# Input-load semaphores of the first stage (modulation and RG-LRU): how the conditioning vector, bias and position tables signal their arrival

A Trainium2 kernel in raw Bass, reviewed for correctness before it was run.

## The reference

~~~python
import math
import jax
import jax.numpy as jnp
from jax import lax
import numpy as np
D_MODEL = 1024
BATCH = 1
SEQ = 128
DEPTH = 1
DEC_BATCH = 1
DEC_SEQ = 1024
PAST_LEN = 128
GRID_W = 64
GLA_HEADS = 4
GLA_KEY = D_MODEL // 2
GLA_VAL = D_MODEL
GLA_DK = GLA_KEY // GLA_HEADS
GLA_DV = GLA_VAL // GLA_HEADS
GATE_RANK = 16
GLA_TAU = 16.0
GLA_CHUNK = 64
S5_WIDTH = D_MODEL
S5_GROUP = 16
S5_GROUPS = S5_WIDTH // S5_GROUP
S5_STATE = 64
S5_CHUNK = 128
LRU_WIDTH = 3 * D_MODEL // 2
LRU_BLOCK = 128
LRU_BLOCKS = LRU_WIDTH // LRU_BLOCK
LRU_CONV = 4
LRU_C = 8.0
MLP_HIDDEN = 4 * D_MODEL
ALPHA = (2.0 * DEPTH) ** 0.25
BETA = (8.0 * DEPTH) ** -0.25
IN_WIDTHS = (GLA_KEY, GLA_KEY, GLA_VAL, GLA_VAL, 2 * GATE_RANK, S5_WIDTH, LRU_WIDTH, LRU_WIDTH, 3 * D_MODEL)
IN_COLS = sum(IN_WIDTHS)
kernel_name = "hybrid_gla_s5_rglru_flow_step"
F32 = jnp.float32
def _flip(z):
    return jnp.flip(z, axis=1)
def _in_splits():
    return tuple(int(i) for i in np.cumsum(IN_WIDTHS)[:-1])
def layer_norm(x, g, b, eps=1e-5):
    xf = x.astype(F32)
    mu = jnp.mean(xf, axis=-1, keepdims=True)
    var = jnp.mean(jnp.square(xf - mu), axis=-1, keepdims=True)
    y = (xf - mu) * lax.rsqrt(var + eps)
    return (y * g.astype(F32) + b.astype(F32)).astype(x.dtype)
def grid_pos_embed(n_tokens, dim):
    rows = n_tokens // GRID_W
    quarter = dim // 4
    omega = 1.0 / (10000.0 ** (jnp.arange(quarter, dtype=F32) / quarter))
    r = jnp.arange(rows, dtype=F32)[:, None, None] * omega
    cl = jnp.arange(GRID_W, dtype=F32)[None, :, None] * omega
    shape = (rows, GRID_W, quarter)
    emb = jnp.concatenate([jnp.broadcast_to(jnp.sin(r), shape), jnp.broadcast_to(jnp.cos(r), shape),
                           jnp.broadcast_to(jnp.sin(cl), shape), jnp.broadcast_to(jnp.cos(cl), shape)], axis=-1)
    return emb.reshape(rows * GRID_W, dim)
def gla_scan(q, k, v, log_a, s0):
    bsz, T, H, DK = q.shape
    DV = v.shape[-1]
    n = T // GLA_CHUNK
    def chunks(z):
        return z.reshape(bsz, n, GLA_CHUNK, H, z.shape[-1])
    q, k, v, log_a = chunks(q), chunks(k), chunks(v), chunks(log_a)
    cum = jnp.cumsum(log_a, axis=2)
    last = cum[:, :, -1:]
    q_dec = q * jnp.exp(cum)
    k_inv = k * jnp.exp(-cum)
    k_end = k * jnp.exp(last - cum)
    mask = jnp.tril(jnp.ones((GLA_CHUNK, GLA_CHUNK), dtype=bool))
    scores = jnp.where(mask, jnp.einsum("bnthk,bnshk->bnhts", q_dec, k_inv), 0.0)
    o_intra = jnp.einsum("bnhts,bnshv->bnthv", scores, v)
    upd = jnp.einsum("bnshk,bnshv->nbhkv", k_end, v)
    decay = jnp.exp(jnp.moveaxis(last[:, :, 0], 1, 0))
    def step(S, inp):
        d, u = inp
        return d[..., None] * S + u, S
    s_fin, s_start = lax.scan(step, s0, (decay, upd))
    o_inter = jnp.einsum("bnthk,nbhkv->bnthv", q_dec, s_start)
    return (o_intra + o_inter).reshape(bsz, T, H, DV), s_fin
def _complex_combine(e1, e2):
    a1r, a1i, b1r, b1i = e1
    a2r, a2i, b2r, b2i = e2
    return (a2r * a1r - a2i * a1i, a2r * a1i + a2i * a1r,
            a2r * b1r - a2i * b1i + b2r, a2r * b1i + a2i * b1r + b2i)
def _real_combine(e1, e2):
    return (e1[0] * e2[0], e2[0] * e1[1] + e2[1])
def s5_scan(u, lam_re, lam_im, log_step, b_re, b_im, c_re, c_im, s_re0, s_im0):
    bsz, T, G, I = u.shape
    n = T // S5_CHUNK
    step = jnp.exp(log_step)[:, None]
    mag = jnp.exp(lam_re * step)
    ang = lam_im * step
    ab_re, ab_im = mag * jnp.cos(ang), mag * jnp.sin(ang)
    den = jnp.square(lam_re) + jnp.square(lam_im)
    nr = ab_re - 1.0
    f_re = (nr * lam_re + ab_im * lam_im) / den
    f_im = (ab_im * lam_re - nr * lam_im) / den
    bb_re = f_re[..., None] * b_re - f_im[..., None] * b_im
    bb_im = f_re[..., None] * b_im + f_im[..., None] * b_re
    u_chunks = jnp.moveaxis(u.reshape(bsz, n, S5_CHUNK, G, I), 1, 0)
    def chunk_step(carry, u_c):
        s_re, s_im = carry
        x_re = jnp.einsum("bcgi,gpi->bcgp", u_c, bb_re)
        x_im = jnp.einsum("bcgi,gpi->bcgp", u_c, bb_im)
        x_re = x_re.at[:, 0].add(ab_re * s_re - ab_im * s_im)
        x_im = x_im.at[:, 0].add(ab_re * s_im + ab_im * s_re)
        a_re = jnp.broadcast_to(ab_re, x_re.shape)
        a_im = jnp.broadcast_to(ab_im, x_im.shape)
        _, _, h_re, h_im = lax.associative_scan(_complex_combine, (a_re, a_im, x_re, x_im), axis=1)
        y = jnp.einsum("bcgp,gip->bcgi", h_re, c_re) - jnp.einsum("bcgp,gip->bcgi", h_im, c_im)
        return (h_re[:, -1], h_im[:, -1]), y
    (s_re, s_im), ys = lax.scan(chunk_step, (s_re0, s_im0), u_chunks)
    return jnp.moveaxis(ys, 0, 1).reshape(bsz, T, G, I), s_re, s_im
def rglru_scan(x, gate_a, gate_i, lam, h0):
    log_a = -LRU_C * jax.nn.softplus(-lam) * jax.nn.sigmoid(gate_a)
    a = jnp.exp(log_a)
    b = jnp.sqrt(-jnp.expm1(2.0 * log_a)) * (jax.nn.sigmoid(gate_i) * x)
    b = b.at[:, 0].add(a[:, 0] * h0)
    _, h = lax.associative_scan(_real_combine, (a, b), axis=1)
    return h, h[:, -1]
def centred_depthwise_conv(x, w, bias):
    T = x.shape[1]
    left = LRU_CONV // 2
    right = LRU_CONV - 1 - left
    xp = jnp.pad(x, ((0, 0), (left, right), (0, 0)))
    return bias + sum(w[j] * xp[:, j:j + T] for j in range(LRU_CONV))
def mixer(h, lw, init):
    gla0, s5re0, s5im0, lru0 = [s.astype(F32) for s in init]
    bsz, T, _ = h.shape
    dt = h.dtype
    proj = h @ lw["w_in"]
    q, k, v, r, glr, u, lx, ly, gates = jnp.split(proj, _in_splits(), axis=-1)
    qh = q.astype(F32).reshape(bsz, T, GLA_HEADS, GLA_DK) * (GLA_DK ** -0.5)
    kh = k.astype(F32).reshape(bsz, T, GLA_HEADS, GLA_DK)
    vh = v.astype(F32).reshape(bsz, T, GLA_HEADS, GLA_DV)
    logits = jnp.einsum("bter,erk->btek", glr.astype(F32).reshape(bsz, T, 2, GATE_RANK),
                        lw["gla_w_gate"].astype(F32)) + lw["gla_b_gate"].astype(F32)
    log_a = (jax.nn.log_sigmoid(logits) / GLA_TAU).reshape(bsz, T, 2, GLA_HEADS, GLA_DK)
    o_f, sg_f = gla_scan(qh, kh, vh, log_a[:, :, 0], gla0[:, 0])
    o_b, sg_b = gla_scan(_flip(qh), _flip(kh), _flip(vh), _flip(log_a[:, :, 1]), gla0[:, 1])
    o = o_f + _flip(o_b)
    mu = jnp.mean(o, axis=-1, keepdims=True)
    var = jnp.mean(jnp.square(o - mu), axis=-1, keepdims=True)
    on = ((o - mu) * lax.rsqrt(var + 1e-5)).reshape(bsz, T, GLA_VAL)
    y_gla = (on * lw["gla_norm_g"].astype(F32) * jax.nn.silu(r.astype(F32))).astype(dt)
    uf = u.astype(F32)
    ug = uf.reshape(bsz, T, S5_GROUPS, S5_GROUP)
    s5p = [lw[nm].astype(F32) for nm in ("s5_b_re", "s5_b_im", "s5_c_re", "s5_c_im")]
    lam_re = lw["s5_lam_re"].astype(F32)
    lam_im = lw["s5_lam_im"].astype(F32)
    log_step = lw["s5_log_step"].astype(F32)
    ys_f, sr_f, si_f = s5_scan(ug, lam_re[0], lam_im[0], log_step[0], *s5p, s5re0[:, 0], s5im0[:, 0])
    ys_b, sr_b, si_b = s5_scan(_flip(ug), lam_re[1], lam_im[1], log_step[1], *s5p, s5re0[:, 1], s5im0[:, 1])
    ys = (ys_f + _flip(ys_b)).reshape(bsz, T, S5_WIDTH) + lw["s5_d"].astype(F32) * uf
    ys = jax.nn.gelu(ys).astype(dt)
    y_s5 = ys * jax.nn.sigmoid(ys @ lw["s5_w_glu"])
    xc = centred_depthwise_conv(lx, lw["lru_conv_w"], lw["lru_conv_b"]).astype(F32)
    xb = xc.reshape(bsz, T, LRU_BLOCKS, LRU_BLOCK)
    ga = jnp.einsum("btnc,encd->btend", xb, lw["lru_w_a"].astype(F32)).reshape(bsz, T, 2, LRU_WIDTH) \
        + lw["lru_b_a"].astype(F32)
    gi = jnp.einsum("btnc,encd->btend", xb, lw["lru_w_i"].astype(F32)).reshape(bsz, T, 2, LRU_WIDTH) \
        + lw["lru_b_i"].astype(F32)
    lam = lw["lru_lam"].astype(F32)
    hf, lf = rglru_scan(xc, ga[:, :, 0], gi[:, :, 0], lam[0], lru0[:, 0])
    hb, lb = rglru_scan(_flip(xc), _flip(ga[:, :, 1]), _flip(gi[:, :, 1]), lam[1], lru0[:, 1])
    y_lru = ((hf + _flip(hb)) * jax.nn.gelu(ly.astype(F32))).astype(dt)
    g_gla, g_s5, g_lru = jnp.split(jax.nn.sigmoid(gates), 3, axis=-1)
    merged = (g_gla * (y_gla @ lw["w_br_gla"]) + g_s5 * (y_s5 @ lw["w_br_s5"])
              + g_lru * (y_lru @ lw["w_br_lru"]))
    out = merged @ lw["w_out"]
    finals = (jnp.stack([sg_f, sg_b], axis=1), jnp.stack([sr_f, sr_b], axis=1),
              jnp.stack([si_f, si_b], axis=1), jnp.stack([lf, lb], axis=1))
    return out, finals
def trunk_layer(x, mod, lw, init):
    shift1, scale1, gate1, shift2, scale2, gate2 = jnp.split(mod[:, None, :], 6, axis=-1)
    mix, finals = mixer(x * (1 + scale1) + shift1, lw, init)
    x = layer_norm(ALPHA * x + gate1 * mix, lw["ln1_g"], lw["ln1_b"])
    hid = jnp.square(jax.nn.relu((x * (1 + scale2) + shift2) @ lw["w_mlp_in"]))
    x = layer_norm(ALPHA * x + gate2 * (hid @ lw["w_mlp_out"]), lw["ln2_g"], lw["ln2_b"])
    return x, finals
def setup_inputs(seed: int = 0) -> dict:
    key = jax.random.key(seed)
    ks = iter(jax.random.split(key, 64))
    L, D = DEPTH, D_MODEL
    def nrm(shape, scale):
        return scale * jax.random.normal(next(ks), shape, F32)
    def unif(shape, lo, hi):
        return jax.random.uniform(next(ks), shape, F32, lo, hi)
    lru_a8 = unif((L, 2, LRU_WIDTH), 0.9, 0.999)
    lru_s = lru_a8 ** (1.0 / LRU_C)
    inp = {}
    inp["x_prompt"] = nrm((BATCH, SEQ, D), 1.0)
    inp["x_sample"] = nrm((DEC_BATCH, DEC_SEQ, D), 1.0)
    inp["state_gla"] = nrm((DEC_BATCH, L, 2, GLA_HEADS, GLA_DK, GLA_DV), 1.0)
    inp["state_s5_re"] = nrm((DEC_BATCH, L, 2, S5_GROUPS, S5_STATE), 0.1)
    inp["state_s5_im"] = nrm((DEC_BATCH, L, 2, S5_GROUPS, S5_STATE), 0.1)
    inp["state_lru"] = nrm((DEC_BATCH, L, 2, LRU_WIDTH), 0.5)
    inp["c"] = nrm((DEC_BATCH, D), 1.0)
    inp["c_ctx"] = nrm((D,), 1.0)
    inp["w_ada"] = nrm((L, D, 6 * D), 0.5 * D ** -0.5)
    inp["b_ada"] = nrm((L, 6 * D), 0.02)
    inp["w_in"] = nrm((L, D, IN_COLS), D ** -0.5)
    inp["gla_w_gate"] = nrm((L, 2, GATE_RANK, GLA_KEY), GATE_RANK ** -0.5)
    inp["gla_b_gate"] = nrm((L, 2, GLA_KEY), 0.1)
    inp["gla_norm_g"] = 1.0 + nrm((L, GLA_VAL), 0.02)
    inp["s5_lam_re"] = -0.5 + nrm((L, 2, S5_GROUPS, S5_STATE), 0.01)
    inp["s5_lam_im"] = jnp.pi * jnp.arange(S5_STATE, dtype=F32) + nrm((L, 2, S5_GROUPS, S5_STATE), 0.01)
    inp["s5_log_step"] = unif((L, 2, S5_GROUPS), math.log(0.001), math.log(0.1))
    inp["s5_b_re"] = nrm((L, S5_GROUPS, S5_STATE, S5_GROUP), (2 * S5_GROUP) ** -0.5)
    inp["s5_b_im"] = nrm((L, S5_GROUPS, S5_STATE, S5_GROUP), (2 * S5_GROUP) ** -0.5)
    inp["s5_c_re"] = nrm((L, S5_GROUPS, S5_GROUP, S5_STATE), S5_STATE ** -0.5)
    inp["s5_c_im"] = nrm((L, S5_GROUPS, S5_GROUP, S5_STATE), S5_STATE ** -0.5)
    inp["s5_d"] = nrm((L, S5_WIDTH), 1.0)
    inp["s5_w_glu"] = nrm((L, S5_WIDTH, S5_WIDTH), S5_WIDTH ** -0.5)
    inp["lru_conv_w"] = nrm((L, LRU_CONV, LRU_WIDTH), LRU_CONV ** -0.5)
    inp["lru_conv_b"] = nrm((L, LRU_WIDTH), 0.02)
    inp["lru_w_a"] = nrm((L, 2, LRU_BLOCKS, LRU_BLOCK, LRU_BLOCK), LRU_BLOCK ** -0.5)
    inp["lru_b_a"] = nrm((L, 2, LRU_WIDTH), 0.1)
    inp["lru_w_i"] = nrm((L, 2, LRU_BLOCKS, LRU_BLOCK, LRU_BLOCK), LRU_BLOCK ** -0.5)
    inp["lru_b_i"] = nrm((L, 2, LRU_WIDTH), 0.1)
    inp["lru_lam"] = jnp.log(lru_s) - jnp.log1p(-lru_s)
    inp["w_br_gla"] = nrm((L, GLA_VAL, D), GLA_VAL ** -0.5)
    inp["w_br_s5"] = nrm((L, S5_WIDTH, D), S5_WIDTH ** -0.5)
    inp["w_br_lru"] = nrm((L, LRU_WIDTH, D), LRU_WIDTH ** -0.5)
    inp["w_out"] = nrm((L, D, D), BETA * D ** -0.5)
    inp["ln1_g"] = 1.0 + nrm((L, D), 0.02)
    inp["ln1_b"] = nrm((L, D), 0.02)
    inp["ln2_g"] = 1.0 + nrm((L, D), 0.02)
    inp["ln2_b"] = nrm((L, D), 0.02)
    inp["w_mlp_in"] = nrm((L, D, MLP_HIDDEN), D ** -0.5)
    inp["w_mlp_out"] = nrm((L, MLP_HIDDEN, D), BETA * MLP_HIDDEN ** -0.5)
    return inp
def reference(x_prompt, x_sample, state_gla, state_s5_re, state_s5_im, state_lru, c, c_ctx,
              w_ada, b_ada, w_in, gla_w_gate, gla_b_gate, gla_norm_g,
              s5_lam_re, s5_lam_im, s5_log_step, s5_b_re, s5_b_im, s5_c_re, s5_c_im, s5_d, s5_w_glu,
              lru_conv_w, lru_conv_b, lru_w_a, lru_b_a, lru_w_i, lru_b_i, lru_lam,
              w_br_gla, w_br_s5, w_br_lru, w_out, ln1_g, ln1_b, ln2_g, ln2_b, w_mlp_in, w_mlp_out):
    bp = x_prompt.shape[0]
    xp = x_prompt
    xs = x_sample + grid_pos_embed(x_sample.shape[1], D_MODEL).astype(x_sample.dtype)
    silu_ctx = jax.nn.silu(c_ctx)[None]
    silu_c = jax.nn.silu(c)
    zero_init = (jnp.zeros((bp, 2, GLA_HEADS, GLA_DK, GLA_DV), F32),
                 jnp.zeros((bp, 2, S5_GROUPS, S5_STATE), F32),
                 jnp.zeros((bp, 2, S5_GROUPS, S5_STATE), F32),
                 jnp.zeros((bp, 2, LRU_WIDTH), F32))
    fin_gla, fin_s5_re, fin_s5_im, fin_lru = [], [], [], []
    for l in range(DEPTH):
        lw = {"w_in": w_in[l], "gla_w_gate": gla_w_gate[l], "gla_b_gate": gla_b_gate[l],
              "gla_norm_g": gla_norm_g[l], "s5_lam_re": s5_lam_re[l], "s5_lam_im": s5_lam_im[l],
              "s5_log_step": s5_log_step[l], "s5_b_re": s5_b_re[l], "s5_b_im": s5_b_im[l],
              "s5_c_re": s5_c_re[l], "s5_c_im": s5_c_im[l], "s5_d": s5_d[l], "s5_w_glu": s5_w_glu[l],
              "lru_conv_w": lru_conv_w[l], "lru_conv_b": lru_conv_b[l], "lru_w_a": lru_w_a[l],
              "lru_b_a": lru_b_a[l], "lru_w_i": lru_w_i[l], "lru_b_i": lru_b_i[l], "lru_lam": lru_lam[l],
              "w_br_gla": w_br_gla[l], "w_br_s5": w_br_s5[l], "w_br_lru": w_br_lru[l], "w_out": w_out[l],
              "ln1_g": ln1_g[l], "ln1_b": ln1_b[l], "ln2_g": ln2_g[l], "ln2_b": ln2_b[l],
              "w_mlp_in": w_mlp_in[l], "w_mlp_out": w_mlp_out[l]}
        mod_ctx = silu_ctx @ w_ada[l] + b_ada[l]
        xp, fin = trunk_layer(xp, mod_ctx, lw, zero_init)
        fin_gla.append(fin[0])
        fin_s5_re.append(fin[1])
        fin_s5_im.append(fin[2])
        fin_lru.append(fin[3])
        mod_lat = silu_c @ w_ada[l] + b_ada[l]
        cache_l = (state_gla[:, l], state_s5_re[:, l], state_s5_im[:, l], state_lru[:, l])
        xs, _ = trunk_layer(xs, mod_lat, lw, cache_l)
    sdt = x_prompt.dtype
    new_state_gla = jnp.stack(fin_gla, axis=1).astype(sdt)
    new_state_s5_re = jnp.stack(fin_s5_re, axis=1).astype(sdt)
    new_state_s5_im = jnp.stack(fin_s5_im, axis=1).astype(sdt)
    new_state_lru = jnp.stack(fin_lru, axis=1).astype(sdt)
    return (xp, xs, new_state_gla, new_state_s5_re, new_state_s5_im, new_state_lru)
_drawn_inputs = setup_inputs
def setup_inputs(seed=0):
    import zlib
    import numpy as np
    out = dict(_drawn_inputs(seed))
    spreads = {}
    factors = {'state_gla': 8.0,
     'state_s5_re': 41.122,
     'state_s5_im': 42.036,
     'state_lru': 17.913,
     'gla_norm_g': 159.267,
     's5_lam_re': 80.13,
     's5_c_re': 38.1,
     's5_c_im': 37.474,
     's5_w_glu': 21.71,
     'lru_b_a': 3.789,
     'ln1_g': 7.841,
     'ln1_b': 7.992,
     'ln2_g': 7.175,
     'ln2_b': 19.53,
     's5_d': 4.206,
     'w_br_s5': 2.811}
    for name, (base, spread) in spreads.items():
        noise = np.random.default_rng([zlib.crc32(name.encode()), seed]).standard_normal(out[name].shape)
        drawn = base * np.exp(spread * noise) if base else spread * noise
        out[name] = jnp.asarray(drawn.astype(out[name].dtype))
    for name, factor in factors.items():
        out[name] = (out[name] * factor).astype(out[name].dtype)
    return out
~~~

## The kernel before

This version failed with a semaphore race:

~~~text
SemaphoreRace: SP (I-64) increments semaphore 138:stage1_small_in from 16 to 32 and is not ordered after Activation (I-3130)'s wait for it >= 16, which can be met by SP (I-53) (incremented it to 16) and also by this update: on hardware the wait may pass after either.
~~~

Parts that the change does not touch are left out, as marked.

~~~python
from contextlib import ExitStack
import numpy as np
import concourse.bass as bass
from concourse import mybir
F32 = mybir.dt.float32
F32R = mybir.dt.float32r
I32 = mybir.dt.int32
ALU = mybir.AluOpType
ACT = mybir.ActivationFunctionType
P = 128
D = 1024
KD = D // P
TC = 128
TS = 1024
T = TC + TS
NB = 3
BW = T // NB
GRID_W = 64
ROWS = TS // GRID_W
ALPHA = 2.0 ** 0.25
LN_EPS = 1e-5
HEADS = 4
DK = 128
DV = 256
RANK = 16
GLA_TAU = 16.0
GCH = 64
NPAIR = T // P
LBLK = 12
CONV = 4
LRU_C = 8.0
NMOD1 = 2 * KD
NROW = KD - 1
LXW = T + 6
LXC = 2
LXS = TC + 5
XCW = LXW - CONV + 1
XCS = LXS - LXC
GROUPS = 64
S5P = 64
S5I = 16
SCH = 8
NCH = T // SCH
NCC = TC // SCH
NCS = TS // SCH
HID = 4 * D
HG = 4
NHG = HID // P // HG
UW = 1024
PROJ0 = 7
(PC_W, PC_B, PC_BA, PC_BI, PC_C, PC_H0, PC_NEG, PC_NEG2) = (0, 4, 5, 7, 9, 11, 13, 15)
NPC = 17
# ... lines 53 to 73 left out
class Core:
    def __init__(self, nc, ctx, dram):
        self.nc, self.ctx, self.dram = nc, ctx, dram
        self.zero = ctx.enter_context(nc.sbuf_tensor("zero", [P, 1], F32))[:, 0:1]
        self.psum = ctx.enter_context(nc.psum_tensor("bank", [P, 8 * 512], F32))
        self.bank = [self.psum[:, i * 512:(i + 1) * 512] for i in range(8)]
        self.stage, self.sems = 1, []
    def sem(self, name):
        self.sems.append(self.nc.alloc_semaphore(name=f"stage{self.stage}_{name}"))
# ... lines 83 to 87 left out
class Stream:
    def __init__(self, core, ctx, name, raw_width=UW):
        nc = core.nc
        self.core = core
        self.memory = ctx.enter_context(nc.sbuf_tensor(f"{name}_raw", [P, 2 * raw_width], F32))
        self.raw = [self.memory[:, s * raw_width:s * raw_width + UW] for s in range(2)]
        self.hi = [ctx.enter_context(nc.sbuf_tensor(f"{name}_hi{s}", [P, UW], F32R)) for s in range(2)]
        self.lo = [ctx.enter_context(nc.sbuf_tensor(f"{name}_lo{s}", [P, UW], F32R)) for s in range(2)]
        self.raw_in = [core.sem(f"{name}_raw_in{s}") for s in range(2)]
        self.hi_done = core.sem(f"{name}_hi_done")
        self.split_done = core.sem(f"{name}_split_done")
        self.proj_done = core.sem(f"{name}_proj_done")
# ... lines 100 to 108 left out
    def split(self, pool, u, par, q, groups_before, width=UW, used=None):
# ... lines 110 to 115 left out
        pool.tensor_tensor(self.hi[par][:, w], self.raw[par][:, w], self.core.zero.to_broadcast([P, width]),
                           ALU.add).then_inc(self.hi_done, 1)
        pool.wait_ge(self.hi_done, u + 1)
        pool.tensor_tensor(self.lo[par][:, w], self.raw[par][:, w], self.hi[par][:, w].bitcast(F32),
                           ALU.subtract).then_inc(self.split_done, 1)
    def split_hi(self, act, u, par, q, used):
        act.wait_ge(self.raw_in[par], 16 * q + 16)
        if used is not None:
            act.wait_ge(used[0], used[1])
        act.activation(self.hi[par][:], self.raw[par], ACT.Copy).then_inc(self.hi_done, 1)
    def split_lo(self, pool, u, par):
        pool.wait_ge(self.hi_done, u + 1)
        pool.tensor_tensor(self.lo[par][:], self.raw[par], self.hi[par][:].bitcast(F32),
                           ALU.subtract).then_inc(self.split_done, 1)
# ... lines 130 to 146 left out
def modulate_and_lru(core, hhi, hlo, mod):
    nc, dram = core.nc, core.dram
    with ExitStack() as ctx:
        ctx.callback(core.end_stage)
        def sb(name, shape, dt=F32):
            return ctx.enter_context(nc.sbuf_tensor(name, shape, dt))
        def sem(name):
            return core.sem(name)
        S = Stream(core, ctx, "lru")
        lw_raw = sb("lw_raw", [P, 4 * P])
        lw_hi = sb("lw_hi", [P, 4 * P], F32R)
        lw_lo = sb("lw_lo", [P, 4 * P], F32R)
        params = sb("lru_params", [P, LBLK, NPC])
        ada = [sb(f"ada{s}", [P, UW]) for s in range(NB)]
        bada = sb("bada", [P, 6 * KD])
        csilu = sb("csilu", [P, KD, 2])
        z = sb("lru_z", [P, LBLK, 2])
        s1 = sb("lru_s1", [P, LBLK, 2])
        s2 = sb("lru_s2", [P, LBLK, 2])
        acc = sb("lru_acc", [P, LBLK, 2])
        tiny = sb("lru_tiny", [P, 1])
        with ExitStack() as early:
            def tmp_sb(name, shape):
                return early.enter_context(nc.sbuf_tensor(name, shape, F32))
            x = tmp_sb("x", [P, KD, T])
            pos_r = tmp_sb("pos_r", [P, KD // 2, ROWS])
            pos_c = tmp_sb("pos_c", [P, KD // 2, GRID_W])
            crow = tmp_sb("crow", [P, 2, D])
            prod = tmp_sb("prod", [P, D])
            dot = tmp_sb("dot", [P, NROW, 2])
            wrow = [tmp_sb(f"wrow{s}", [P, D]) for s in range(5)]
            wcol = [tmp_sb(f"wcol{s}", [P, UW]) for s in range(4)]
            h = [tmp_sb(f"h{s}", [P, BW]) for s in range(4)]
        lx = sb("lx", [P, LXW])
        ly = [sb(f"ly{s}", [P, T]) for s in range(2)]
        xc = [sb(f"xc{s}", [P, XCW]) for s in range(2)]
        xc_hi = sb("xc_hi", [P, T], F32R)
        xc_lo = sb("xc_lo", [P, T], F32R)
        rt = [sb(f"rt{d}", [P, T]) for d in range(2)]
        it = [sb(f"it{d}", [P, T]) for d in range(2)]
        at = [sb(f"at{d}", [P, T]) for d in range(2)]
        ht = [sb(f"ht{d}", [P, T]) for d in range(2)]
        y = sb("lru_y", [P, T])
        fin = sb("lru_fin", [P, 2, LBLK])
        (params_in, lw_in, lw_hi_done, lw_done, zero_done, z_done, c_done, dve_s, act_s, x_mm, x_free, y_mm,
         y_free, g_mm, g_free, ada_used, conv_done, xh_done, xl_done, tanh_done, s_done, f_done, b_done, dir_done, y_done,
         y_out, fin_out, mod_done) = (
            sem(n) for n in (
                "params_in", "lw_in", "lw_hi_done", "lw_done", "zero_done", "z_done", "c_done", "dve_s", "act_s",
                "x_mm", "x_free", "y_mm", "y_free", "g_mm", "g_free", "ada_used", "conv_done", "xh_done", "xl_done",
                "tanh_done", "s_done", "f_done", "b_done", "dir_done", "y_done", "y_out", "fin_out", "mod_done"))
        ada_in = [sem(f"ada_in{s}") for s in range(NB)]
        small_in, crow_in, silu_done, row_used, col_used, pos_done, h_done, hi_done, lo_done = (
            sem(n) for n in ("small_in", "crow_in", "silu_done", "row_used", "col_used", "pos_done", "h_done", "hi_done",
                             "lo_done"))
        wrow_in = [sem(f"wrow_in{s}") for s in range(5)]
        wcol_in = [sem(f"wcol_in{s}") for s in range(4)]
        x_in = [sem(f"x_in{k}") for k in range(KD)]
        GN = 4 * NB
        NCOL = NMOD1 - NROW
        NLATE = 6 * KD - NMOD1
        with nc.Block() as block:
            @block.sync
            def _(sync):
                sync.sem_inc(S.split_done, 2)
                def load_x(i):
                    if i < LBLK:
                        S.load(sync, 2 * i, 0, dram["lru_units"][2 * i])
                def load_y(i):
                    if i < LBLK:
                        S.load(sync, 2 * i + 1, 1, dram["lru_units"][2 * i + 1])
                def load_gates(i):
                    if i < LBLK:
                        if i:
                            sync.wait_ge(lw_done, i)
                        sync.dma_start(lw_raw[:], dram["lru_w"][i]).then_inc(lw_in, 16)
                def load_ada(i):
                    for a in range(NB * i, min(NB * i + NB, NLATE)):
                        if i:
                            sync.wait_ge(ada_used, a - NB + 1)
                        sync.dma_start(ada[a % NB][:], dram["w_ada"][NCOL + a]).then_inc(ada_in[a % NB], 16)
                def load_row(m):
                    if m >= 5:
                        sync.wait_ge(row_used, 2 * (m - 4))
                    sync.dma_start(wrow[m % 5][:], dram["w_ada_rows"][m]).then_inc(wrow_in[m % 5], 16)
                def load_col(m):
                    if m >= 4:
                        sync.wait_ge(col_used, m - 3)
                    sync.dma_start(wcol[m % 4][:], dram["w_ada"][m]).then_inc(wcol_in[m % 4], 16)
                def load_pixels(k):
                    sync.dma_start(x[:, k, :], dram["x_t"][k]).then_inc(x_in[k], 16)
                def store_y(i):
                    sync.wait_ge(y_done, i + 1)
                    sync.dma_start(dram["y_lru"][i + 1], y[:]).then_inc(y_out, 16)
                sync.dma_start(csilu[:], dram["cvec"]).then_inc(small_in, 16)
                sync.dma_start(crow[:].rearrange("p c d -> p (c d)"),
                               dram["crow"].rearrange("c d -> (c d)").partition_broadcast(P)).then_inc(crow_in, 16)
                for m in range(4):
                    load_col(m)
                    load_row(m)
                load_row(4)
                sync.dma_start(bada[:], dram["bada"]).then_inc(small_in, 16)
                sync.dma_start(pos_r[:], dram["pos_r"]).then_inc(small_in, 16)
                sync.dma_start(pos_c[:], dram["pos_c"]).then_inc(small_in, 16)
                for k in range(4):
                    load_pixels(k)
                load_row(5)
                load_col(4)
                load_row(6)
                load_col(5)
                for k in range(4, KD):
                    load_pixels(k)
                for m in range(6, NCOL):
                    load_col(m)
                load_x(0)
                load_y(0)
                sync.dma_start(params[:, :, 0:PC_NEG], dram["lru_params"]).then_inc(params_in, 16)
                load_gates(0)
                load_ada(0)
                load_x(1)
                load_y(1)
                load_x(2)
                load_gates(1)
                load_ada(1)
                for i in range(LBLK):
                    if i:
                        store_y(i - 1)
                    load_y(i + 2)
                    load_x(i + 3)
                    load_gates(i + 2)
                    load_ada(i + 2)
                store_y(LBLK - 1)
                sync.dma_start(dram["new_lru"], fin[:]).then_inc(fin_out, 16)
                sync.wait_ge(fin_out, 16)
                sync.wait_ge(y_out, 16 * LBLK)
            @block.gpsimd
            def _(pool):
                def gates_lo(i):
                    pool.wait_ge(lw_hi_done, i + 1)
                    pool.tensor_tensor(lw_lo[:], lw_raw[:], lw_hi[:].bitcast(F32), ALU.subtract).then_inc(lw_done, 1)
                pool.memset(core.zero, 0.0).then_inc(zero_done, 1)
                pool.memset(tiny[:], 1e-30).then_inc(zero_done, 1)
                S.split_lo(pool, 0, 0)
                S.split_lo(pool, 1, 1)
# ... lines 291 to 300 left out
            def _(pe):
                def late(a):
                    pe.wait_ge(ada_in[a % NB], 16 * (a // NB + 1))
                    c0 = BW + 2 * a
                    return [(core.bank[7][:, c0:c0 + 2], ada[a % NB][:, k * P:(k + 1) * P], csilu[:, k, :]) for k in range(KD)]
                def band(u, b, out, a=NLATE):
                    cols = slice(b * BW, (b + 1) * BW)
# ... lines 308 to 321 left out
                def x_band(i, b):
                    n = NB * i + b
                    if i == 0:
                        pe.wait_ge(lo_done, KD * (b + 1))
                    if n >= 2:
                        pe.wait_ge(x_free, n - 1)
# ... lines 328 to 334 left out
                def gates(i, first, count):
# ... lines 336 to 338 left out
                    for g in range(first, first + count):
# ... lines 340 to 347 left out
                        pe.matmul(out, lw_lo[:, w], xc_hi[:, cols], start=False, stop=True).then_inc(g_mm, 1)
                pe.wait_ge(silu_done, 1)
                for m in range(NCOL):
                    pe.wait_ge(wcol_in[m % 4], 16 * (m // 4 + 1))
                    for k in range(KD):
                        mm = pe.matmul(core.bank[7][:, 2 * m:2 * m + 2], wcol[m % 4][:, k * P:(k + 1) * P],
                                       csilu[:, k, :], start=(k == 0), stop=(k == KD - 1))
                    mm.then_inc(col_used, 1)
                for b in range(NB):
                    x_band(0, b)
# ... lines 358 to 367 left out
            def _(act):
# ... lines 369 to 382 left out
                    act.wait_ge(x_mm, NB * i + b + 1)
                    src = core.bank[(NB * i + b) % 2]
                    if b == 0:
                        act.activation(lx[:, LXC:LXC + TC], src[:, 0:TC], ACT.Copy)
                        ins = act.activation(lx[:, LXS:LXS + BW - TC], src[:, TC:BW], ACT.Copy)
                    else:
                        c0 = LXS + b * BW - TC
                        ins = act.activation(lx[:, c0:c0 + BW], src[:, 0:BW], ACT.Copy)
                    ins.then_inc(x_free, 1)
                def evac_y(i):
                    if i >= 2:
                        act.wait_ge(y_done, i - 1)
                    for b in range(NB):
                        act.wait_ge(y_mm, NB * i + b + 1)
                        act.activation(ly[i % 2][:, b * BW:(b + 1) * BW], core.bank[2 + b][:, 0:BW],
                                       ACT.Gelu_apprx_tanh).then_inc(y_free, 1)
                def high_part(i):
                    act.wait_ge(conv_done, i + 1)
                    if i:
                        act.wait_ge(g_mm, GN * i)
                    act.activation(xc_hi[:, 0:TC], xc[i % 2][:, 0:TC], ACT.Copy)
                    act.activation(xc_hi[:, TC:T], xc[i % 2][:, XCS:XCS + TS], ACT.Copy).then_inc(xh_done, 1)
                def sigmoids(i, first, count):
                    for g in range(first, first + count):
                        q, b = divmod(g, NB)
                        d = q // 2
                        if i and b == 0:
                            act.wait_ge(b_done if q % 2 == 0 else dir_done, 2 * (i - 1) + d + 1)
                        dst = rt[d] if q % 2 == 0 else it[d]
                        col = (PC_BA if q % 2 == 0 else PC_BI) + d
                        act.wait_ge(g_mm, GN * i + g + 1)
                        act.activation(dst[:, b * BW:(b + 1) * BW], core.bank[5 + g % 3][:, 0:BW], ACT.Sigmoid,
                                       bias=params[:, i, col:col + 1]).then_inc(g_free, 1)
                def decays(i):
                    act.wait_ge(g_free, GN * (i + 1))
                    if i:
                        act.wait_ge(y_done, i)
                    for d in range(2):
                        act.activation(at[d][:], rt[d][:], ACT.Exp, scale=params[:, i, PC_NEG + d:PC_NEG + d + 1])
                        act.activation(ht[d][:], rt[d][:], ACT.Exp,
                                       scale=params[:, i, PC_NEG2 + d:PC_NEG2 + d + 1]).then_inc(act_s, 1)
                    for d in range(2):
                        act.wait_ge(act_s, 2 * i + d + 1)
                        act.activation(rt[d][:], rt[d][:], ACT.Tanh,
                                       scale=params[:, i, PC_C + d:PC_C + d + 1]).then_inc(tanh_done, 1)
                def roots(i):
                    for d in range(2):
                        act.wait_ge(s_done, 2 * i + d + 1)
                        act.activation(rt[d][:], ht[d][:], ACT.Sqrt, bias=tiny[:, 0:1]).then_inc(f_done, 1)
                act.wait_ge(small_in, 16)
                act.activation(csilu[:], csilu[:], ACT.Silu).then_inc(silu_done, 1)
                act.wait_ge(crow_in, 16)
                act.activation(crow[:], crow[:], ACT.Silu).then_inc(silu_done, 1)
                for n in range(NB * KD):
                    b, k = divmod(n, KD)
                    act.wait_ge(h_done, n + 1)
                    act.activation(hhi[:, k, b * BW:(b + 1) * BW], h[n % 4][:], ACT.Copy).then_inc(hi_done, 1)
                    if n == 1:
                        unit_hi(0)
                    if n == 3:
                        unit_hi(1)
                act.wait_ge(params_in, 16)
                lam = params[:, :, PC_C:PC_C + 2]
                gates_hi(0)
                act.activation(z[:], lam, ACT.Abs).then_inc(z_done, 1)
                act.wait_ge(z_done, 1)
                act.activation(z[:], z[:], ACT.Exp, scale=-1.0).then_inc(z_done, 1)
                act.wait_ge(zero_done, 3)
                for b in range(NB):
                    evac_x(0, b)
                unit_hi(2)
                high_part(0)
                evac_y(0)
                for i in range(LBLK):
                    for b in range(NB):
                        if i + 1 < LBLK:
                            evac_x(i + 1, b)
                        sigmoids(i, 4 * b, 4)
                        if b == 0:
                            unit_hi(2 * i + 3)
                    unit_hi(2 * i + 4)
                    gates_hi(i + 1)
                    if i == 0:
                        act.wait_ge(c_done, 1)
                    decays(i)
                    if i + 1 < LBLK:
                        high_part(i + 1)
                    roots(i)
                    if i + 1 < LBLK:
                        evac_y(i + 1)
                act.wait_ge(ada_used, NLATE)
                act.activation(mod[:, NMOD1:6 * KD, :],
                               core.bank[7][:, BW:BW + 2 * NLATE].rearrange("p (m c) -> p m c", c=2),
                               ACT.Copy).then_inc(mod_done, 1)
            @block.vector
            def _(dve):
                st = Chain(dve, dve_s)
                def coefficients():
                    dve.wait_ge(z_done, 2)
# ... lines 482 to 503 left out
                        ins = dve.scalar_tensor_tensor(x[:], lx[:, n:n + XCW], params[:, i, PC_W + n:PC_W + n + 1], x[:],
                                                       ALU.mult, ALU.add)
                        if n < 3:
                            st(ins)
                    ins.then_inc(conv_done, 1)
                    dve.wait_ge(conv_done, i + 1)
                def low_part(i):
                    dve.wait_ge(xh_done, i + 1)
                    dve.tensor_tensor(xc_lo[:, 0:TC], xc[i % 2][:, 0:TC], xc_hi[:, 0:TC].bitcast(F32), ALU.subtract)
                    dve.tensor_tensor(xc_lo[:, TC:T], xc[i % 2][:, XCS:XCS + TS], xc_hi[:, TC:T].bitcast(F32),
                                      ALU.subtract).then_inc(xl_done, 1)
                def gated(i, d):
                    dve.wait_ge(g_free, GN * i + 2 * NB * (d + 1))
                    st.mark(dve.tensor_tensor(it[d][:, 0:TC], it[d][:, 0:TC], xc[i % 2][:, 0:TC], ALU.mult))
                    st.mark(dve.tensor_tensor(it[d][:, TC:T], it[d][:, TC:T], xc[i % 2][:, XCS:XCS + TS], ALU.mult))
                def squares(i):
                    for d in range(2):
                        dve.wait_ge(tanh_done, 2 * i + d + 1)
                        dve.scalar_tensor_tensor(ht[d][:], ht[d][:], 1.0, rt[d][:], ALU.add, ALU.mult).then_inc(s_done, 1)
                def scans(i):
                    for d in range(2):
                        dve.wait_ge(f_done, 2 * i + d + 1)
                        st.sync()
                        dve.tensor_tensor(it[d][:], it[d][:], rt[d][:], ALU.mult).then_inc(b_done, 1)
                        dve.wait_ge(b_done, 2 * i + d + 1)
                        for lo, hi, init in ((0, TC, 0.0), (TC, T, params[:, i, PC_H0 + d:PC_H0 + d + 1])):
                            a, b, o = (v[d][:, lo:hi] for v in (at, it, ht))
                            if d:
                                a, b, o = rev(a), rev(b), rev(o)
                            st.mark(dve.tensor_tensor_scan(o, a, b, init, ALU.mult, ALU.add))
                        st.sync()
                        dve.sem_inc(dir_done, 1)
                def combine(i):
                    for d, at_t in ((0, TC - 1), (1, 0)):
                        st.mark(dve.tensor_copy(fin[:, d, i:i + 1], ht[d][:, at_t:at_t + 1]))
                    if i:
                        dve.wait_ge(y_out, 16 * i)
                    dve.wait_ge(y_free, NB * (i + 1))
                    st(dve.tensor_tensor(y[:], ht[0][:], ht[1][:], ALU.add))
                    dve.tensor_tensor(y[:], y[:], ly[i % 2][:], ALU.mult).then_inc(y_done, 1)
                def modulation():
                    dve.wait_ge(silu_done, 2)
                    for m in range(NROW):
                        dve.wait_ge(wrow_in[m % 5], 16 * (m // 5 + 1))
                        for c in range(2):
                            ins = dve.scalar_tensor_tensor(prod[:], wrow[m % 5][:], 1.0, crow[:, c, :], ALU.mult, ALU.mult,
                                                           accum_out=dot[:, m, c:c + 1])
                            ins.then_inc(row_used, 1)
                            dve.wait_ge(row_used, 2 * m + c + 1)
                    dve.wait_ge(small_in, 64)
                    for k in range(KD):
                        dve.wait_ge(x_in[k], 16)
                        xs = x[:, k, TC:].rearrange("p (r c) -> p r c", c=GRID_W)
                        dve.tensor_tensor(xs, xs, grid_table(pos_r, pos_c, k), ALU.add).then_inc(pos_done, 1)
                    bias = bada[:, 0:NMOD1].unsqueeze(2).to_broadcast([P, NMOD1, 2])
                    dve.wait_ge(col_used, NCOL)
                    st.mark(dve.tensor_tensor(mod[:, 0:NROW, :], dot[:], bias[:, 0:NROW], ALU.add))
                    st(dve.tensor_tensor(mod[:, NROW:NMOD1, :], core.bank[7][:, 0:2 * NCOL].rearrange("p (m c) -> p m c", c=2),
                                         bias[:, NROW:NMOD1], ALU.add))
                    st(dve.tensor_scalar(mod[:, KD:2 * KD, :], mod[:, KD:2 * KD, :], 1.0, None, ALU.add))
                    dve.wait_ge(pos_done, KD)
                    for n in range(NB * KD + 1):
                        if n < NB * KD:
                            b, k = divmod(n, KD)
                            if n >= 4:
                                dve.wait_ge(lo_done, n - 3)
                            lo, hi = b * BW, (b + 1) * BW
                            parts = [(0, lo, TC), (1, TC, hi)] if b == 0 else [(1, lo, hi)]
                            for c, x0, x1 in parts:
                                ins = dve.tensor_scalar(h[n % 4][:, x0 - lo:x1 - lo], x[:, k, x0:x1], mod[:, KD + k, c:c + 1],
                                                        mod[:, k, c:c + 1], ALU.mult, ALU.add)
                            ins.then_inc(h_done, 1)
                        if n:
                            b, k = divmod(n - 1, KD)
                            cols = slice(b * BW, (b + 1) * BW)
                            dve.wait_ge(hi_done, n)
                            dve.tensor_tensor(hlo[:, k, cols], h[(n - 1) % 4][:], hhi[:, k, cols].bitcast(F32),
                                              ALU.subtract).then_inc(lo_done, 1)
                modulation()
                dve.wait_ge(lo_done, NB * KD)
                st(dve.memset(lx[:], 0.0))
                dve.sem_inc(zero_done, 1)
                dve.wait_ge(params_in, 16)
                convolve(0)
                low_part(0)
                coefficients()
                for i in range(LBLK):
                    gated(i, 0)
                    if i + 1 < LBLK:
                        convolve(i + 1)
                    gated(i, 1)
                    squares(i)
                    if i + 1 < LBLK:
                        low_part(i + 1)
                    scans(i)
                    combine(i)
                dve.wait_ge(mod_done, 1)
                rest = mod[:, NMOD1:6 * KD, :]
                dve.tensor_tensor(rest, rest, bada[:, NMOD1:6 * KD].unsqueeze(2).to_broadcast([P, NLATE, 2]),
# ... lines 603 to 605 left out
def gla(core, hhi, hlo):
    nc, dram = core.nc, core.dram
    with ExitStack() as ctx:
        ctx.callback(core.end_stage)
        def sb(name, shape, dt=F32):
            return ctx.enter_context(nc.sbuf_tensor(name, shape, dt))
        def sem(name):
            return core.sem(name)
        S = Stream(core, ctx, "gla")
# ... lines 615 to 635 left out
        eps = sb("gla_eps", [P, 1])
        (small_in, state_in, lg_mm, lg_free, ln_done, cum_done, ec_done, gated, tp_mm, tp_free, sc_mm, st_done,
         o_mm, o_done, ns_mm, ns_free, sq_done, y_done, y_out, head_ready, act_s, dve_s, const_done, final_done,
         ) = (
            sem(n) for n in (
                "small_in", "state_in", "lg_mm", "lg_free", "ln_done", "cum_done", "ec_done", "gated", "tp_mm",
                "tp_free", "sc_mm", "st_done", "o_mm", "o_done", "ns_mm", "ns_free", "sq_done", "y_done", "y_out",
                "head_ready", "act_s", "dve_s", "const_done", "final_done"))
# ... lines 644 to 646 left out
        UPH = 6
        NSTEP = 2 * NPAIR
        STEPS = [(0, n) for n in range(NPAIR)] + [(1, 0)] + [(1, n) for n in range(NPAIR - 1, 0, -1)]
# ... lines 650 to 667 left out
        with nc.Block() as block:
            @block.sync
            def _(sync):
                S.prime(sync)
                S.load(sync, 0, 0, dram["gla_units"][0])
                sync.dma_start(wgate[0:64], dram["gla_wgate"]).then_inc(small_in, 16)
                sync.dma_start(params[:], dram["gla_params"]).then_inc(small_in, 16)
                sync.dma_start(keep[:], dram["keep"]).then_inc(small_in, 16)
                sync.dma_start(ident[:], dram["ident"]).then_inc(small_in, 16)
                with sync.Fori(0, HEADS) as h:
                    for j in range(UPH):
# ... lines 679 to 784 left out
            def _(act):
# ... lines 786 to 793 left out
                PER = 6
# ... lines 795 to 835 left out
            def _(dve):
# ... lines 837 to 840 left out
                dve.sem_inc(y_done, 1)
                dve.wait_ge(small_in, 64)
                dve.wait_ge(const_done, 6)
                head = st.n
                PER = 64
# ... lines 846 to 928 left out
NBT = GROUPS // G4
LAGS = SCH + 1
KW = SCH * S5I
def s5_and_gates(core, hhi, hlo):
    nc, dram = core.nc, core.dram
    with ExitStack() as ctx:
        ctx.callback(core.end_stage)
        def sb(name, shape, dt=F32):
            return ctx.enter_context(nc.sbuf_tensor(name, shape, dt))
# ... lines 938 to 940 left out
        UNITS_U, UNITS_G = KD, 3 * KD
        UNITS = UNITS_U + UNITS_G
        BANDS_U = NB * UNITS_U
        LEAD = 12
        LAST = NBT
        RESET = (NCC, NCS)
        S = Stream(core, ctx, "s5")
# ... lines 948 to 959 left out
        with ExitStack() as early:
            def tmp_sb(name, shape):
                return early.enter_context(nc.sbuf_tensor(name, shape, F32))
# ... lines 963 to 989 left out
        HN = NCH + 2
# ... lines 991 to 1023 left out
        T_ITEM, K_ITEM, Y_ITEM = [0], [], []
# ... lines 1025 to 1035 left out
        with nc.Block() as block:
# ... lines 1037 to 1408 left out
            def _(dve):
                st = Chain(dve, dve_s)
                TT, TS_, STT = dve.tensor_tensor, dve.tensor_scalar, dve.scalar_tensor_tensor
                M, A_, SB = ALU.mult, ALU.add, ALU.subtract
# ... lines 1413 to 1418 left out
                ROUND = 1.5 * 2.0 ** 23
# ... lines 1420 to 1526 left out
                for q in range(4):
                    gs = slice(4 * G4 * q, 4 * G4 * (q + 1))
                    NG = 4 * G4
# ... lines 1530 to 1606 left out
def merge(core, mod, x1, xsum):
    nc, dram = core.nc, core.dram
    with ExitStack() as ctx:
        ctx.callback(core.end_stage)
        def sb(name, shape, dt=F32):
            return ctx.enter_context(nc.sbuf_tensor(name, shape, dt))
# ... lines 1613 to 1616 left out
        ORDER = [list(range(8)), [8, 9, 10, 11, 0, 1, 2, 3, 4, 5, 6, 7], [8, 9, 10, 11, 0, 1, 2, 3],
                 [4, 5, 6, 7, 8, 9, 10, 11], list(range(8))]
        USED = [0, 64, 160, 224, 288]
        FILL = [0, 8, 20, 28, 36]
        UNIT = [0, 8, 24, 32, 40]
        S = Stream(core, ctx, "mrg")
# ... lines 1623 to 1626 left out
        pos_c = sb("mrg_pos_c", [P, KD // 2, GRID_W])
        pos_in, pos_done = sem("pos_in"), sem("pos_done")
        gt = [sb(f"gt{s}", [P, T]) for s in range(2)]
        (used, filled, hi_f, glu_done, mix_done, dve_s, merged_done) = (
# ... lines 1631 to 1674 left out
        with nc.Block() as block:
# ... lines 1676 to 1801 left out
            def _(dve):
# ... lines 1803 to 1858 left out
                for m in range(KD):
                    par = m % 2
                    dve.wait_ge(gt_in[par], 16 * (4 * (OUT - 1) + m // 2 + 1))
                    xs = gt[par][:, TC:].rearrange("p (r c) -> p r c", c=GRID_W)
                    dve.tensor_tensor(xs, xs, grid_table(pos_r, pos_c, m), ALU.add).then_inc(pos_done, 1)
                    dve.wait_ge(S.bank_free[par], 3 * (4 * OUT + m // 2) + 6)
                    dve.wait_ge(pos_done, m + 1)
                    dve.scalar_tensor_tensor(x1[:, m, :], gt[par][:], ALPHA, yin[par][:], ALU.mult, ALU.add).then_inc(mix_done, 1)
                    dve.wait_ge(mix_done, m + 3)
# ... lines 1868 to 1871 left out
def layer_norm(core, x, xsum, gain, bias, name, store=None):
    nc, dram = core.nc, core.dram
    with ExitStack() as ctx:
        ctx.callback(core.end_stage)
        def sb(n, shape, dt=F32):
            return ctx.enter_context(nc.sbuf_tensor(f"{name}_{n}", shape, dt))
# ... lines 1878 to 1944 left out
def mlp(core, mod, x1, xsum):
    nc, dram = core.nc, core.dram
    with ExitStack() as ctx:
        ctx.callback(core.end_stage)
        def sb(name, shape, dt=F32):
            return ctx.enter_context(nc.sbuf_tensor(name, shape, dt))
        def sem(name):
            return core.sem(name)
        UG = 2 * HG
        GPG = NB * (HG + KD)
        S = Stream(core, ctx, "mlp")
# ... lines 1956 to 1960 left out
        sq = sb("mlp_sq", [P, BW])
        (h_done, hi_done, lo_done, scaled, ahi_done, alo_done, alo_free, dve_s) = (
            sem(n) for n in ("h_done", "hi_done", "lo_done", "scaled", "ahi_done", "alo_done", "alo_free", "mlp_dve"))
        out_free = [sem(f"out_free{s}") for s in range(2)]
        sum_s = sem("sum_s")
        def cum(j):
            return NB * (j + 1) if j < HG else NB * HG + 2 * NB * (j - HG + 1)
        with nc.Block() as block:
# ... lines 1969 to 1985 left out
            def _(pe):
                with pe.Fori(0, NHG) as i:
                    for j in range(HG):
# ... lines 1989 to 1994 left out
                        for k in range(KD):
                            pe.wait_ge(lo_done, k + 1)
                            w = slice(k * P, (k + 1) * P)
                            for b in range(NB):
# ... lines 1999 to 2024 left out
            def _(act):
                for k in range(KD):
                    act.wait_ge(h_done, k + 1)
                    act.activation(hhi[:, k, :], rl[k % 2][:], ACT.Copy).then_inc(hi_done, 1)
                act.wait_ge(lo_done, KD)
                with act.Fori(0, NHG) as i:
                    for j in range(HG):
# ... lines 2032 to 2039 left out
            def _(dve):
                for k in range(KD + 1):
                    if k < KD:
                        if k >= 2:
                            dve.wait_ge(lo_done, k - 1)
                        for c, cols in ((0, slice(0, TC)), (1, slice(TC, T))):
                            ins = dve.tensor_scalar(rl[k % 2][:, cols], x1[:, k, cols], mod[:, 4 * KD + k, c:c + 1],
                                                    mod[:, 3 * KD + k, c:c + 1], ALU.mult, ALU.add)
                        ins.then_inc(h_done, 1)
                    if k:
                        dve.wait_ge(hi_done, k)
                        dve.tensor_tensor(hlo[:, k - 1, :], rl[(k - 1) % 2][:], hhi[:, k - 1, :].bitcast(F32),
                                          ALU.subtract).then_inc(lo_done, 1)
                for k in range(KD):
                    dve.tensor_scalar(x1[:, k, :], x1[:, k, :], ALPHA, None, ALU.mult).then_inc(scaled, 1)
                dve.wait_ge(scaled, KD)
                PER = NB * HG
# ... lines 2057 to 2088 left out
def build(nc, dram):
    with ExitStack() as ctx:
        core = Core(nc, ctx, dram)
        mod = ctx.enter_context(nc.sbuf_tensor("mod", [P, 6 * KD, 2], F32))
        with ExitStack() as hctx:
            hhi = hctx.enter_context(nc.sbuf_tensor("hhi", [P, KD, T], F32R))
            hlo = hctx.enter_context(nc.sbuf_tensor("hlo", [P, KD, T], F32R))
# ... lines 2096 to 2098 left out
        x1 = ctx.enter_context(nc.sbuf_tensor("x1", [P, KD, T], F32))
        xsum = ctx.enter_context(nc.sbuf_tensor("xsum", [P, T], F32))
# ... lines 2101 to 2119 left out
def layout(a):
# ... lines 2121 to 2125 left out
    out = tables()
    out["cvec"] = np.ascontiguousarray(np.stack([f["c_ctx"], f["c"][0]], axis=1).reshape(KD, P, 2).transpose(1, 0, 2))
    out["bada"] = np.ascontiguousarray(f["b_ada"][0].reshape(6 * KD, P).T)
    out["w_ada"] = units(f["w_ada"][0], slice(NROW, None))
# ... lines 2130 to 2181 left out
SCRATCH = {"gates": (3 * KD, P, T), "y_lru": (LBLK + 1, P, T), "y_gla": (KD + 2, P, T), "y_s5": (KD, P, T),
           "u_d": (D, SCH, NCH), "y_d": (D, SCH, NCH),
           "s5_tab": (NBT, P, 2, G4, NCH), "kd": (GROUPS, S5I, 2 * SCH - 1, S5I)}
OUTPUTS = {"new_lru": (P, 2, LBLK), "new_gla": (2 * HEADS, DK, DV), "new_s5": (P, 2, GROUPS), "y": (KD, P, T)}
def kernel(**inputs):
# ... lines 2187 to 2190 left out
    for name, a in layout(inputs).items():
        arrays[f"in_{name}"] = a
        dram[name] = nc.dram_tensor(f"in_{name}", a.shape, mybir.dt.from_np(a.dtype), kind="ExternalInput").ap()
    for name, shape in SCRATCH.items():
        dram[name] = nc.dram_tensor(f"mid_{name}", shape, F32, kind="Internal").ap()
    for name, shape in OUTPUTS.items():
        dram[name] = nc.dram_tensor(f"out_{name}", shape, F32, kind="ExternalOutput").ap()
# ... lines 2198 to 2205 left out
~~~

## The change

The conditioning vector gets a completion semaphore of its own, `cvec_in`, so that the Scalar engine can start its Silu as soon as that one small load lands. The bias and the two position tables stay on `small_in`, and the Vector engine waits for all three together before it adds the position embedding. This removes the reported semaphore race and keeps the early start of the modulation matmuls.

~~~diff
--- before.py
+++ after.py
@@ -195,10 +195,10 @@
                 "params_in", "lw_in", "lw_hi_done", "lw_done", "zero_done", "z_done", "c_done", "dve_s", "act_s",
                 "x_mm", "x_free", "y_mm", "y_free", "g_mm", "g_free", "ada_used", "conv_done", "xh_done", "xl_done",
                 "tanh_done", "s_done", "f_done", "b_done", "dir_done", "y_done", "y_out", "fin_out", "mod_done"))
         ada_in = [sem(f"ada_in{s}") for s in range(NB)]
-        small_in, crow_in, silu_done, row_used, col_used, pos_done, h_done, hi_done, lo_done = (
-            sem(n) for n in ("small_in", "crow_in", "silu_done", "row_used", "col_used", "pos_done", "h_done", "hi_done",
+        cvec_in, small_in, crow_in, silu_done, row_used, col_used, pos_done, h_done, hi_done, lo_done = (
+            sem(n) for n in ("cvec_in", "small_in", "crow_in", "silu_done", "row_used", "col_used", "pos_done", "h_done", "hi_done",
                              "lo_done"))
         wrow_in = [sem(f"wrow_in{s}") for s in range(5)]
         wcol_in = [sem(f"wcol_in{s}") for s in range(4)]
         x_in = [sem(f"x_in{k}") for k in range(KD)]
@@ -237,9 +237,9 @@
                     sync.dma_start(x[:, k, :], dram["x_t"][k]).then_inc(x_in[k], 16)
                 def store_y(i):
                     sync.wait_ge(y_done, i + 1)
                     sync.dma_start(dram["y_lru"][i + 1], y[:]).then_inc(y_out, 16)
-                sync.dma_start(csilu[:], dram["cvec"]).then_inc(small_in, 16)
+                sync.dma_start(csilu[:], dram["cvec"]).then_inc(cvec_in, 16)
                 sync.dma_start(crow[:].rearrange("p c d -> p (c d)"),
                                dram["crow"].rearrange("c d -> (c d)").partition_broadcast(P)).then_inc(crow_in, 16)
                 for m in range(4):
                     load_col(m)
@@ -428,9 +428,9 @@
                 def roots(i):
                     for d in range(2):
                         act.wait_ge(s_done, 2 * i + d + 1)
                         act.activation(rt[d][:], ht[d][:], ACT.Sqrt, bias=tiny[:, 0:1]).then_inc(f_done, 1)
-                act.wait_ge(small_in, 16)
+                act.wait_ge(cvec_in, 16)
                 act.activation(csilu[:], csilu[:], ACT.Silu).then_inc(silu_done, 1)
                 act.wait_ge(crow_in, 16)
                 act.activation(crow[:], crow[:], ACT.Silu).then_inc(silu_done, 1)
                 for n in range(NB * KD):
@@ -549,9 +549,9 @@
                             ins = dve.scalar_tensor_tensor(prod[:], wrow[m % 5][:], 1.0, crow[:, c, :], ALU.mult, ALU.mult,
                                                            accum_out=dot[:, m, c:c + 1])
                             ins.then_inc(row_used, 1)
                             dve.wait_ge(row_used, 2 * m + c + 1)
-                    dve.wait_ge(small_in, 64)
+                    dve.wait_ge(small_in, 48)
                     for k in range(KD):
                         dve.wait_ge(x_in[k], 16)
                         xs = x[:, k, TC:].rearrange("p (r c) -> p r c", c=GRID_W)
                         dve.tensor_tensor(xs, xs, grid_table(pos_r, pos_c, k), ALU.add).then_inc(pos_done, 1)
~~~

## The check

The check is the build for the chip, then a run in the instruction-level simulator with its race detector on. The run must end, and the outputs must be finite and agree with the reference within bounds. The ways it can end:

A. it passes
B. a data race: two accesses to the same memory (SBUF, PSUM or DRAM) that nothing orders, a PSUM bank conflict among them
C. a semaphore race: a wait that different increments can meet, or an increment or clear that is not ordered with a wait and can change what the wait sees
D. deadlock or hang: instructions wait on each other for ever, whether the build finds the cycle, the simulator stops, or the run times out
E. NaN or inf turns up in an output or on the way
F. wrong values: finite, but they differ from the reference by more than the check allows
G. a read of memory that was never written or still holds another tile's data, or an access out of bounds
H. the build refuses the kernel: no space, an operand or instruction that the hardware rules do not allow, or a check of the builder such as low-precision accumulation
I. the chip stops the program with an error

## The review, before the run

**The reported race.** Before, four loads counted on `small_in`, and the Scalar engine waited for 16 of 64. Any of the in-flight loads could supply those counts. The Trainium skill's DMA page says that loads on one queue may complete out of order, and that a shared count does not tell which bytes landed.

Now `csilu` is the only load on `cvec_in`, and `act.wait_ge(cvec_in, 16)` is its only wait. One increment of 16 meets one wait of 16, so nothing else can satisfy it.

**What remains on `small_in`.** `bada`, `pos_r` and `pos_c` add 3 × 16 = 48. `dve.wait_ge(small_in, 48)` needs all three, and no increment follows. Leaving 64 there would have hung; it was changed. The late bias add at the end also reads `bada` on the Vector engine, after that wait. Among the lines shown, no other stage-1 wait uses `small_in`; the stage named gla has its own, with four loads and a wait of 64.

**Unpacking.** Ten names on the left match ten strings in the generator, in the same order. One extra semaphore should fit: `small_in` was number 138, and about 25 more in this stage stays below 256.

**Other DMA semaphores in the stage.**
- `crow_in`, `params_in`, `fin_out` and each `x_in[k]` count a single load or store.
- `wcol_in[m % 4]`: `load_col` waits `col_used >= m - 3`, reached only after PE waited for and used column m-4. Safe for m = 4..8.
- `wrow_in[m % 5]`: rows 5 and 6 wait `row_used` 2 and 4, which both products of rows 0 and 1 supply. Safe.
- `ada_in[a % NB]`: for `a >= NB`, the load waits `ada_used >= a - NB + 1`. Safe.
- `lw_in`: gated by `lw_done`. `y_out`: store i follows `y_done` i+1, which follows the Vector engine's wait for 16·i. Safe.

**Compute semaphores.** `silu_done` is raised twice by the Scalar engine, in order, so PE's wait for 1 means `csilu` and the Vector engine's wait for 2 adds `crow`. `zero_done` has three increments from two engines; the wait shown asks for all three.

**Deadlock.** SP can stall at `load_row(5)` until `row_used` is 2. That needs `silu_done` 2, `crow_in` and row 0, all issued earlier. `load_col(4)` needs only column 0 and `csilu`. `unit_hi(0)` inside the `h` loop waits for a load behind `load_col(8)`, which needs `col_used` 5 and nothing from that loop. No cycle.

**Buffer reuse.** `lx` and its followers reuse the space of `x`, `wrow`, `wcol[0]` and `crow`. The memset of `lx` comes after `dve.wait_ge(lo_done, NB * KD)`. By then the Vector engine has also waited for `col_used` 9, all `hi_done` values, every pixel load and every row. `csilu`, `bada` and `tiny` lie outside the early region.

`h[n % 4]` is rewritten after `lo_done >= n - 3`, which covers the Scalar engine's read too.

**PSUM.** Columns 0 to 17 of bank 7 are read after `col_used` 9. PE's next work waits for `lo_done`, which follows that read. Each column group ends before the next one's `start` clears the bank's written-bits; the data stays.

**Numerics.** The row path forms fp32 dot products through `accum_out`, with a `row_used` wait after each. `mod[:, 0:7]` and `mod[:, 7:16]` are both complete before the +1 on rows 8 to 15. The arithmetic is unchanged here.

**Least trusted place.** The earlier race stopped the run early, so the later stages are unproven in this exact version. Much of them is not shown: the Fori loops of gla, the s5 stage, and the reload of x in `merge`. A second shared DMA semaphore there, or a wrong value, is the main remaining risk. Nothing visible points to one.

Chances: A 74%, B 5%, C 7%, D 3%, E 1%, F 6%, G 2%, H 1%, I 1%.

Forecast: A

## The result

The version passed the check.

## Why

The tool message for the earlier version names the fault. SP's I-64 takes `small_in` from 16 to 32 and is not ordered after the Scalar engine's wait for 16. In that version `csilu`, `bada`, `pos_r` and `pos_c` all counted on this semaphore. A wait for 16 of 64 could pass on counts that did not come from `csilu`, so it did not prove that `csilu` had landed.

**The new semaphore.** One load raises it, `sync.dma_start(csilu[:], dram["cvec"]).then_inc(cvec_in, 16)`, and one wait reads it, `act.wait_ge(cvec_in, 16)`. That wait asks for everything the semaphore ever gets in this stage. No second increment is left to arrive beside it.

**The old semaphore.** The three remaining loads give 3 × 16 = 48, and the Vector engine waits for all of it with `dve.wait_ge(small_in, 48)`. No order among the three matters, because only the full sum passes. The position adds come after this wait on the same engine, and so do the three instructions shown that read `bada`.

Several small slips would have broken or weakened this; none was run.
- With 64 left in the Vector wait, only 48 would ever arrive. The Vector engine would stop before the position add, and the Scalar engine would then stop at `act.wait_ge(h_done, n + 1)`.
- With 16 or 32 in that wait, the wait itself would no longer ask for all three loads.
- With the Scalar wait moved and the load left on `small_in`, `cvec_in` would stay at 0. `silu_done` would never rise, and PE would stop at `pe.wait_ge(silu_done, 1)`.
- With the new name at different places in the two lists, semaphore names and variables would no longer match. The code uses the variables alone, so only tool messages would mislead; a missing string would fail the unpacking.

**Other shared load semaphores.** `wcol_in[0]` takes columns 0, 4 and 8, reaching 16, 32 and 48. PE waits for 16 before it uses column 0. Column 4 is loaded only after `sync.wait_ge(col_used, m - 3)` with m = 4, which asks for 1. So PE has passed its wait for 16 before the next increment exists. Column 8 asks for 5, which means column 4 was used. `wrow_in[0]` and `wrow_in[1]` work the same way: rows 5 and 6 wait for `row_used` 2 and 4, after both products of rows 0 and 1.

**Reused space.** `lx` and the tiles after it lie where `x`, `wrow` and the other early tiles were. The Vector engine clears `lx` only after `dve.wait_ge(lo_done, NB * KD)`. By that point it has passed its waits for every row, every `x_in[k]` and `col_used` 9.

The two versions differ only in this signalling, and the first stopped with the reported race while the second passed. That pair decides that splitting the semaphore cured the reported race.

The evidence does not settle how close other places are to failing. It gives no error margins, and it does not show how the left-out parts of the later stages keep their order, only that they passed.

## On a chip

The pass comes from the simulator and its race detector; nothing shown ran on a chip. The Trainium skill, page "ScalarE: Activation LUTs", measures exp up to 165 ULP off on inputs in [1, 2) and calls the budget for sqrt loose, and this stage feeds both Exp and Sqrt into long scans.

## The review in hindsight

The forecast was right. The step that decided it was counting both halves of the split: one increment of 16 against one wait of 16 on `cvec_in`, and 3 × 16 = 48 against the changed wait on `small_in`. The review then checked most of the other load semaphores for the same pattern and traced SP's queue for a cycle, so it did not rest on the reported race alone.

Some verdicts went further than the printed code. For `ada_in` it wrote "the load waits `ada_used >= a - NB + 1`. Safe." The wait is printed, but the instructions that raise `ada_used` are not, so the line shows only that the load is gated. That the gate opens after the buffer's last read is an inference, which the pass supports. The `lw_in` verdict has the same gap, since the wait on `lw_in` is not printed.

The review put its remaining doubt on the later stages, since the earlier run had stopped at the race. The pass of the whole check answers that doubt for the simulator, though not by any line shown.

## What to carry to other kernels

A wait for part of what several in-flight loads add to one semaphore does not say which load landed; the Trainium skill, page "DMA: Bandwidth & Descriptors", asks for one semaphore per in-flight slot. Give a load that is needed early its own semaphore, or wait for the full sum. When a load moves to another semaphore, recount every wait on the old one, because a total left unchanged can no longer be reached. Where a semaphore serves a ring of buffers, check that each new load waits for the last use of the buffer it overwrites, and that this use follows the previous wait on that semaphore.
